# A change to a kernel

A Trainium2 kernel in raw Bass. Each change is traced through the code before it is run; then its result is given, and at the end why.

## The inputs

From the reference program:

~~~python
D_MODEL = 2048
BATCH = 1
SEQ = 256
DEPTH = 2
N_EVEN = (DEPTH + 1) // 2
N_ODD = DEPTH // 2
N_MEM = 256
ROPE_THETA = 500000.0
ROT_FRAC = 4
EPS = 1e-6
Q_BLOCK = 128
MLA_HEADS = 8
MLA_Q_RANK = 512
MLA_KV_RANK = 256
MLA_NOPE = 128
MLA_ROPE = 64
MLA_V = 128
MOBA_HEADS = 8
MOBA_DH = 128
MOBA_BLOCK = 256
MOBA_TOPK = 3
MOBA_QCHUNK = 32
SWA_HEADS = 16
SWA_KV_HEADS = 2
SWA_DH = 64
SWA_WINDOW = 128
DIL_HEADS = 6
DIL_DH = 128
DIL_PATTERNS = ((128, 1), (512, 4), (2048, 16))
MEM_HEADS = 4
MEM_DH = 128
MEMQ_W = MEM_HEADS * MEM_DH
EVEN_VW = MLA_HEADS * MLA_V + MOBA_HEADS * MOBA_DH + MEMQ_W
EVEN_SPLITS = (MLA_Q_RANK, MLA_KV_RANK, MLA_ROPE, 3 * MOBA_HEADS * MOBA_DH, MEMQ_W, EVEN_VW)
EVEN_IN = sum(EVEN_SPLITS)
ODD_VW = SWA_HEADS * SWA_DH + DIL_HEADS * DIL_DH + MEMQ_W
ODD_SPLITS = ((SWA_HEADS + 2 * SWA_KV_HEADS) * SWA_DH, 3 * DIL_HEADS * DIL_DH, MEMQ_W, ODD_VW)
ODD_IN = sum(ODD_SPLITS)
GRID_W = 64
CTX_LEN = 256
N_MIXERS = 2
N_LRU = (DEPTH + 1) // 2
def setup_inputs(seed=0):
    out = dict(first_inputs(seed))
    for name, value in second_inputs(seed + 1).items():
        if name != "x":
            out[name + "_2"] = value
    return out
def setup_inputs(seed=0):
    import zlib
    import numpy as np
    out = dict(_drawn_inputs(seed))
    spreads = {}
    factors = {'ev_norm_g': 8.0,
     'ev_q_norm_g': 8.0,
     'ev_kv_norm_g': 8.0,
     'ev_mem_norm_g': 8.0,
     'od_norm_g': 8.0,
     'od_sinks': 33.362,
     'od_mem_norm_g': 8.0,
     'final_norm_g': 2.807,
     'lru_conv_b_2': 3.117,
     'lru_gate_b_2': 25.695,
     'att_q_norm_2': 8.0,
     'att_k_norm_2': 8.0,
     'att_lambda_2': 6.981,
     'att_subln_2': 4.822}
    for name, (base, spread) in spreads.items():
        noise = np.random.default_rng([zlib.crc32(name.encode()), seed]).standard_normal(out[name].shape)
        drawn = base * np.exp(spread * noise) if base else spread * noise
        out[name] = __import__('jax').numpy.asarray(drawn.astype(out[name].dtype))
    for name, factor in factors.items():
        out[name] = (out[name] * factor).astype(out[name].dtype)
    return out
~~~

## The kernel

This version passes the check below. Parts that the changes do not touch are left out, as marked.

~~~python
import math
from contextlib import ExitStack
import numpy as np
import concourse.bass as bass
from concourse import mybir
F32 = mybir.dt.float32
F32R = mybir.dt.float32r
ACT = mybir.ActivationFunctionType
ALU = mybir.AluOpType
AX = mybir.AxisListType.X
P = 128
SEQ = 256
D = 2048
KT = D // P
TT = SEQ // P
EPS = 1e-6
NEG = -1e30
MLA_HEADS, MLA_QR, MLA_KVR, NOPE, ROPE, MLA_DV = 8, 512, 256, 128, 64, 128
MOBA_HEADS, DH = 8, 128
MEM_HEADS = 4
MEMW = MEM_HEADS * DH
EV_VW = MLA_HEADS * MLA_DV + MOBA_HEADS * DH + MEMW
EV_CKV = MLA_QR
EV_KPE = EV_CKV + MLA_KVR
# ... lines 25 to 34 left out
OD_QD = OD_VC + SWA_KV * SWA_DH
OD_KD = OD_QD + DIL_HEADS * DH
OD_VD = OD_KD + DIL_HEADS * DH
OD_QM = OD_VD + DIL_HEADS * DH
OD_GATE = OD_QM + MEMW
OD_VW = SWA_HEADS * SWA_DH + DIL_HEADS * DH + MEMW
OD_IN = OD_GATE + OD_VW
# ... lines 42 to 47 left out
CHUNK = 512
SLOTS = 4
UNIT = 2 * CHUNK
CONSTS = {}
def _lay_consts():
    at = 0
# ... lines 54 to 63 left out
        at, width = CONSTS[name]
# ... lines 65 to 100 left out
for _t, _tile in enumerate(VECTORS):
    _row = 0
    for _name, _, _n in _tile:
# ... lines 104 to 115 stand in the diff
    for _u in range(_n):
# ... lines 117 to 127 stand in the diff
        self.q, self.k, self.v, self.gate, self.y0 = q, k, v, gate, y0
        self.mask, self.scale = mask, scale
        self.mod_layer, self.mod_chunk0, self.mod0 = mod_layer, mod_chunk0, mod0
        self.mem, self.sink = mem, sink
EV_Y_B = MLA_HEADS
EV_Y_M = MLA_HEADS + MOBA_HEADS
OD_Y_D = SWA_HEADS * SWA_DH // P
OD_Y_M = OD_Y_D + DIL_HEADS
SC128, SC64 = DH ** -0.5, SWA_DH ** -0.5
MEM_EV = Heads("mem_ev", 0, 2, "plain", EV_QM, 0, MEMW, EV_GATE + EV_Y_M * P, EV_Y_M, None, SC128, 0, 0, 0, mem=0)
# ... lines 138 to 149 stand in the diff
    with ctx:
        def sb(name, shape, dtype=F32, owner=ctx):
            return owner.enter_context(nc.sbuf_tensor(name, shape, dtype))
        def sem(name):
            return ctx.enter_context(nc.semaphore(name))
        PS = ctx.enter_context(nc.psum_tensor("ps", [P, 8, CHUNK], F32))
        X = sb("x_res", [P, TT, D])
        CST = sb("consts", [P, NCONST_ALL])
        GT = sb("vectors_t", [P, VEC_COL[-1]])
        CS = sb("cond_t", [P, 4 * KT + P], F32R)
        MODT = sb("mod_t", [P, 2, 48, 2])
        BC = sb("bcast", [P, 272])
        ST = sb("stats", [P, 9, 4])
        HS = sb("head_stats", [P, 2, 16])
        SC = sb("scalars", [P, 512])
# ... lines 165 to 179 left out
        BUF = sb("second_block", [P, 17536])
        FTH = sb("features_hi", [P, KT, 2 * SEQ], F32R)
        FTL = sb("features_lo", [P, KT, 2 * SEQ], F32R)
        def const(name):
            at, width = CONSTS[name]
# ... lines 185 to 187 left out
        def vec(name, k=0, n=1):
            return GT[:, VEC_AT[name] + k:VEC_AT[name] + k + n]
        def at(v, i=None, per=0):
            return v if i is None else i * per + v
# ... lines 192 to 197 left out
        ident = const("ident")
        SUBG, QG, KG, SINK = BC[:, 0:128], BC[:, 128:192], BC[:, 192:256], BC[:, 256:272]
        MKV = MKVB[:].rearrange("p (l t c) -> p l t c", l=2, t=TT)
        HE = HB[:, 0:TT * EV_W].rearrange("p (t c) -> p t c", c=EV_W)
        HO = HB[:, 0:TT * OD_IN].rearrange("p (t c) -> p t c", c=OD_IN)
        MEMX = MEMB[:].rearrange("p (t d) -> p t d", t=TT)
        GR = GRB[:].rearrange("p (v c) -> p v c", c=P)
        HQ = AR[:, 0:TT * EV_LAT].rearrange("p (t c) -> p t c", c=EV_LAT)
        LV, LVP = AR[:, 2048:2304], AR[:, 2304:2432]
        COND = AR[:, 2432:2464].rearrange("p (k v) -> p k v", v=2)
# ... lines 208 to 213 stand in the diff
        KS = a_ks.rearrange("p (a t c) -> p a t c", a=2, t=TT)
        QKT = a_qkt.rearrange("p (a c) -> p a c", a=2)
        QRT = a_qrt.rearrange("p (a c) -> p a c", a=2)
# ... lines 217 to 223 stand in the diff
        FG = BUF[:, 12288:12288 + D]
        TMP_B = BUF[:, 14336:16384].rearrange("p (j c) -> p j c", j=4)
        YL = BUF[:, 0:KT * 2 * SEQ].rearrange("p (k s) -> p k s", s=2 * SEQ)
        l_xc, l_gw, l_ri, SG, l_hs, LAF, LWF = carve(BUF, 8192, (1024, 1024, 2048, 512, 1024, 1024, 1024))
        XC = l_xc.rearrange("p (b c s) -> p b c s", b=2, c=2)
        GW = l_gw.rearrange("p (b j d) -> p b j d", b=2, j=4)
# ... lines 230 to 238 left out
        SQX, SQL, SQC = (SC[:, j:j + 8].rearrange("p (t c) -> p t c", t=TT) for j in (72, 56, 64))
        MSC = SC[:, 440:504]
        G_LAT, G_CTX, G_ATT = BUF[:, 12288:14336], BUF[:, 14336:16384], BUF[:, 0:D]
        ONES = BUF[:, 17408:17536]
        def DIAG(j):
            first = (16384 if j < 8 else D) + (j % 2) * 512
            return BUF[:, first:first + 512].rearrange("p (k d) -> p k d", k=4)
        d_qk, d_v, d_g, d_y, d_qkt, d_e, d_pt, d_os = carve(BUF, 0, (3072, 2048, 1024, 4096, 3072, 2048, 1024, 1024))
        RQK = d_qk.rearrange("p (t c) -> p t c", t=6)
        RV = d_v.rearrange("p (t c) -> p t c", t=4)
        RG = d_g.rearrange("p (t c) -> p t c", t=2)
        DYT = d_y.rearrange("p (k s) -> p k s", s=SEQ)
# ... lines 251 to 257 left out
        DYH, DYL = FTH[:, :, 0:SEQ], FTL[:, :, 0:SEQ]
# ... lines 259 to 262 left out
        s_hi, s_lo, s_lop, s_wused = map(sem, ("weights_hi", "weights_lo_by_vector", "weights_lo_by_gpsimd", "weight_units_used"))
        s_vt, s_vec, s_cond, s_cs = map(sem, ("vectors_transposed", "vectors_ready", "cond_hi", "cond_ready"))
        s_sq, s_sqc, s_ms, s_rt, s_rs = map(sem, ("squares_summed", "chunk_squares_summed", "mean_square", "root_taken", "rstd_ready"))
        s_xn, s_xt, s_tmp, s_xh, s_xl = map(sem, ("rows_normalized", "rows_transposed", "features_scaled", "features_hi", "features_lo"))
        s_ge, s_rh, s_re = map(sem, ("chunk_evicted", "residual_gated", "residual_added"))
        s_rope, s_kpe, s_kpt = map(sem, ("rope_done", "kpe_transposed", "kpe_ready"))
# ... lines 269 to 273 left out
        s_mods, s_modt, s_modb, s_modd, s_msc = map(sem, ("mod_rows_ready", "mod_transposed", "mod_biased", "mod_ready", "mod_scale_ready"))
        s_dve = sem("vector_step")
        s_lam, s_exl, s_ltab, s_xf = map(sem, ("lru_decay_ready", "lru_exp_ready", "lru_table_ready", "x_final"))
        SQUARED = np.cumsum([2, 2, 4, 2, 2, 0, 2]).tolist()
# ... lines 278 to 281 left out
        s_yhi, s_ylo = map(sem, ("y_hi", "y_lo"))
# ... lines 283 to 297 left out
        def landed(U, i=None, per=0):
            return at(16 * (U // SLOTS + 1), i, 16 * per // SLOTS)
        def lo_made(U, i=None, per=0, turns=0):
# ... lines 301 to 305 left out
        def _(sp):
# ... lines 307 to 317 left out
            def unit(U, w, k0, nk, col, n, i=None, per=0):
                dst = RA[:, U % SLOTS, 0:nk * n].rearrange("p (k n) -> p k n", k=nk)
                cols = col if i is None else sp.snap(col)
                if U + per >= SLOTS:
                    sp.wait_ge(*lo_made(U + per - SLOTS, i, per, 1 if per else 0))
                src = w.rearrange("(k p) n -> p k n", p=P)[:, k0:k0 + nk, bass.ds(cols, n)]
                sp.dma_start(dst, src).then_inc(s_w[U % SLOTS], 16)
            def chunks(stage, w, col0, count, n=CHUNK, kt=KT, behind=None):
                per = -(-kt // 2)
                for c in range(count):
                    for u in range(per):
                        unit(UNIT0[stage] + c * per + u, w, u * 2, min(2, kt - u * 2), col0 + c * CHUNK, n)
                        if behind is not None and c * per + u == SLOTS - 1:
                            behind()
# ... lines 332 to 338 left out
            def rest_of_inputs():
                sp.dma_start(X[:], t["x"].rearrange("b (t p) d -> p (b t) d", p=P)).then_inc(s_x, 16)
# ... lines 341 to 349 left out
            chunks("uq", t["ev_w_uq"][0], 0, 3, kt=4)
            chunks("ukv", t["ev_w_ukv"][0], 0, 4, kt=2)
# ... lines 352 to 361 stand in the diff
            def lru_units(i):
                loop = i is not None
                for b in range(2):
                    n = sp.snap(i * 2 + b) if loop else b
                    for part in range(2):
                        for half in range(2):
                            U = UNIT0["lru_in"] + b * 4 + part * 2 + half
# ... lines 369 to 399 left out
        def _(pe):
            def split_ready(U, i=None, per=0):
                pe.wait_ge(*lo_made(U, i, per))
            def multiply(U, k0, nk, kt, n, tiles, x, i=None, per=0, hold=None):
                split_ready(U, i, per)
                wh, wl = (W[:, U % SLOTS, 0:nk * n].rearrange("p (k n) -> p k n", k=nk) for W in (WH, WL))
                for k in range(k0, k0 + nk):
                    for m, bank in tiles:
                        if hold is not None and k == k0 and m == hold[0]:
                            pe.wait_ge(*hold[1])
                        xh, xl = x(k, m)
                        for j, (a, w) in enumerate(((xh, wh), (xh, wl), (xl, wh))):
                            mm = pe.matmul(PS[:, bank, 0:n], a, w[:, k - k0, :], start=(k == 0 and j == 0), stop=(k == kt - 1 and j == 2))
                mm.then_inc(s_wused, 1)
# ... lines 414 to 417 left out
            def chunk(stage, c, kt, n, x, i=None, per=0, step=0):
                g = CHUNK0[stage] + c
                if g >= 2:
                    pe.wait_ge(s_ge, at(g - 1, i, step))
                product(stage, c, kt, n, [(m, 2 * (g % 2) + m) for m in range(TT)], x, i, per)
            def residual(stage, kt):
                for c in range(4):
                    if c >= 2:
                        pe.wait_ge(s_re, RES0[stage] + c - 1)
                    product(stage, c, kt, CHUNK, [(m, 2 * (c % 2) + m) for m in range(TT)], xt)
            def xt(k, m):
                cols = slice(k * SEQ + m * P, k * SEQ + (m + 1) * P)
                return ATH[:, cols], ATL[:, cols]
            fills = [0]
            def to_features(rows, first=0, count=8, before=None):
                for j in range(first, first + count):
                    q = fills[0]
                    if q >= 4:
                        pe.wait_ge(s_tmp, q - 3)
                    if before is not None:
                        before(j)
                    for k in range(2):
                        for tt in range(TT):
                            col = (k * TT + tt) * P
                            mm = pe.transpose(PS[:, 4 + q % 4, col:col + P], rows(tt, 2 * j + k), ident)
                    mm.then_inc(s_xt, 1)
                    fills[0] += 1
            def tiles_of(rows):
# ... lines 446 to 465 stand in the diff
                mod = "mod_" + h.name
                with pe.Fori(0, h.turns) as i:
                    n = lambda a, plus: i * 2 + (h.n0 + a + plus)
                    pair = h.kind == "swa"
                    for a in range(1 if pair else 2):
# ... lines 471 to 473 left out
                        for tt in range(TT):
                            mm = pe.transpose(PS[:, 2 + a, SEQ + tt * P:SEQ + (tt + 1) * P], KS[:, a, tt, :], ident)
                        if h.kind == "mla":
                            for tt in range(TT):
                                mm = pe.transpose(PS[0:ROPE, 6 + a, tt * P:(tt + 1) * P], QS[:, a, tt, NOPE:NOPE + ROPE], ident)
                        mm.then_inc(s_t1, 2 if pair else 1)
                    fill_mod(mod, range(0, 2), i)
                    for a in range(2):
# ... lines 482 to 486 left out
                        for tt in range(TT):
                            mla = h.kind == "mla"
                            mm = pe.matmul(PS[:, 6 + a, tt * SEQ:(tt + 1) * SEQ], qk[:, tt * P:(tt + 1) * P], qk[:, SEQ:2 * SEQ],
# ... lines 490 to 521 left out
                    for a in range(1 if pair else 2):
# ... lines 523 to 525 left out
                        mm.then_inc(s_yt, 2 if pair else 1)
# ... lines 527 to 530 left out
            for v, rows in enumerate(VEC_ROWS):
                mm = pe.transpose(PS[:, 0, v * P:v * P + rows], GR[0:rows, v, :], ident[0:rows, 0:rows])
            mm.then_inc(s_vt, 1)
# ... lines 534 to 550 left out
            to_features(tiles_of(X), 4, 4)
            chunk("mkv1", 1, KT, CHUNK, mem1)
# ... lines 553 to 573 stand in the diff
                chunk("ukv", c, 2, CHUNK, lambda k, m: xt(k + 4, m))
# ... lines 575 to 581 stand in the diff
            to_features(tiles_of(X), before=x_complete("ev_out"))
            features_ready()
# ... lines 584 to 595 stand in the diff
            pe.wait_ge(s_re, RES0["lru_out"])
            pe.wait_ge(s_xn, 1)
# ... lines 598 to 600 left out
            with pe.Fori(0, KT // 2) as i:
                for b in range(2):
                    n = lambda plus: i * 2 + (b + plus)
                    pe.wait_ge(s_xc, n(1))
                    for part in range(2):
                        if part:
                            pe.wait_ge(s_gs, n(1))
                        for half in range(2):
                            U = UNIT0["lru_in"] + b * 4 + part * 2 + half
                            split_ready(U, i, 8)
                            features_ready(0 if half else 4)
                            for k in range(8):
                                w = slice(k * P, (k + 1) * P)
                                kk = half * 8 + k
                                for j, (W, x) in enumerate(((WH, FTH), (WH, FTL), (WL, FTH))):
                                    mm = pe.matmul(PS[:, part * 2 + b, :], W[:, U % SLOTS, w], x[:, kk, :],
                                                   start=(kk == 0 and j == 0), stop=(kk == KT - 1 and j == 2))
                            mm.then_inc(s_wused, 1)
# ... lines 619 to 640 left out
            product("lru_out", 0, KT, CHUNK, all_tiles(0), lru_y)
# ... lines 642 to 645 left out
            product("lru_out", 1, KT, CHUNK, all_tiles(1), ft)
            for c in range(2, 4):
                pe.wait_ge(s_re, RES0["lru_out"] + c - 1)
                product("lru_out", c, KT, CHUNK, all_tiles(c), ft)
# ... lines 650 to 672 left out
                multiply(UNIT0["att_in"] + 32 + u, 2 * v, 2, KT, CHUNK, tiles, ft, i, 32, hold)
# ... lines 674 to 703 left out
            def weights_values(i, s):
# ... lines 705 to 708 left out
                for kt in range(4):
                    mm = pe.matmul(PS[:, 7, 0:P], DPT[:, s % 2, kt * P:(kt + 1) * P], RV[:, kt, j * P:(j + 1) * P],
                                   start=(kt == 0), stop=(kt == 3))
                mm.then_inc(s_e11, 1)
            def y_transposes(i, bank):
                pe.wait_ge(s_oy, i + 1)
                for j in range(4):
                    for tt in range(TT):
                        col = (j % 2 * TT + tt) * P
                        mm = pe.transpose(PS[:, bank + j // 2, col:col + P], OS[:, tt, j * P:(j + 1) * P], ident)
                mm.then_inc(s_dyt, 1)
# ... lines 720 to 731 left out
            to_features(tiles_of(XN), 0, 4)
            lat = fills[0] - 4
# ... lines 734 to 739 stand in the diff
                    pe.wait_ge(s_xn, 4)
                if u >= 4:
# ... lines 742 to 785 left out
        def _(act):
# ... lines 787 to 796 left out
            def his(stage, units, n=UNIT, i=None, per=0):
                for u in units:
                    hi(UNIT0[stage] + u, n, i, per)
            def squares(r, rows, junk):
                for j, row in enumerate(rows):
                    if SQUARED[r] - len(rows) + j:
                        act.wait_ge(s_sq, SQUARED[r] - len(rows) + j)
                    act.activation(junk[:, 0:row.shape[-1]], row, ACT.Square, accum_out=ST[:, r, j:j + 1]).then_inc(s_sq, 1)
            sums = [0]
            def chunk_squares(tiles, sums_of, c, junk):
                for tt in range(TT):
                    if sums[0]:
                        act.wait_ge(s_sqc, sums[0])
                    act.activation(junk, tiles[:, tt, c * CHUNK:(c + 1) * CHUNK], ACT.Square, accum_out=sums_of[:, tt, c:c + 1]).then_inc(s_sqc, 1)
                    sums[0] += 1
            def root(r, n):
                act.wait_ge(s_ms, r + 1)
                act.activation(ST[:, r, 0:n], ST[:, r, 0:n], ACT.Sqrt).then_inc(s_rt, 1)
            fills = [0]
            def scale_features(scale, shift, tmp, first=0, count=8):
                for j in range(first, first + count):
                    q = fills[0]
                    fills[0] += 1
                    act.wait_ge(s_xt, q + 1)
                    if q >= 4:
                        act.wait_ge(s_xl, q - 3)
                    for k in range(2):
                        ins = act.activation(tmp[:, q % 4, k * SEQ:(k + 1) * SEQ], PS[:, 4 + q % 4, k * SEQ:(k + 1) * SEQ], ACT.Identity,
                                             scale=scale(2 * j + k), bias=0.0 if shift is None else shift(2 * j + k))
                    ins.then_inc(s_tmp, 1)
            def evict(stage, c, dest, r, j0=0, n=CHUNK, silu=False, i=None, step=0):
                g = CHUNK0[stage] + c
                act.wait_ge(s_wused, at(multiplied(stage, c), i, 8 * step))
                for m in range(TT):
                    ins = act.activation(dest(m), PS[:, 2 * (g % 2) + m, 0:n], ACT.Silu if silu else ACT.Copy,
                                         scale=ST[:, r, j0 + m:j0 + m + 1])
                ins.then_inc(s_ge, 1)
# ... lines 834 to 903 left out
            narrow = 2 * (EV_LAT - EV_CKV)
# ... lines 905 to 910 left out
            def to_rows(H, c, i=None):
                return lambda m: H[:, m, c * CHUNK:(c + 1) * CHUNK] if i is None else H[:, m, bass.ds(i * 1024 + c * CHUNK, CHUNK)]
            def split_and_evict(stage, H, c, r, silu, i=None):
# ... lines 914 to 921 stand in the diff
                for c in range(7, 9):
# ... lines 923 to 934 stand in the diff
            uq = lambda c: (lambda m: HE[:, m, EV_QA + c * CHUNK:EV_QA + (c + 1) * CHUNK])
            ukv = lambda c: (lambda m: HE[:, m, EV_KVA + c * CHUNK:EV_KVA + (c + 1) * CHUNK])
# ... lines 937 to 949 left out
            act.wait_ge(s_re, RES0["od_out"])
# ... lines 951 to 954 left out
            with act.Fori(0, 4) as i:
                for c in range(2):
                    split_and_evict("od_b", HO, c, 3, False, i)
            with act.Fori(0, 1) as i:
# ... lines 959 to 968 stand in the diff
                head_loop(h)
# ... lines 970 to 977 stand in the diff
            root(4, 2)
            act.wait_ge(s_sq, SQUARED[4])
            for c, units in enumerate((range(18, 22), range(22, 31), range(31, 36))):
                his("od_out", units)
                act.wait_ge(s_re, RES0["od_out"] + c + 1)
                chunk_squares(X, SQX, c, BUF[:, 0:CHUNK])
            his("lru_in", range(0, 4))
            act.wait_ge(s_re, RES0["lru_out"])
# ... lines 986 to 992 left out
            for tt in range(TT):
                act.wait_ge(s_xf, tt + 1)
                if tt:
                    act.wait_ge(s_sq, SQUARED[6] - 1)
                act.activation(BUF[:, 0:D], X[:, tt, :], ACT.Square, accum_out=ST[:, 6, tt:tt + 1]).then_inc(s_sq, 1)
# ... lines 998 to 1001 left out
            def y_hi(first, count, dest, src):
                for k in range(first, first + count):
                    act.copy(dest[:, k, :], src[:, k, :]).then_inc(s_yhi, 1)
# ... lines 1005 to 1031 left out
            def gate_rows_out(dest, j, bank):
                act.wait_ge(s_gb, j + 1)
                act.copy(dest[:, j % 4 * CHUNK:(j % 4 + 1) * CHUNK], PS[:, bank, :]).then_inc(s_gbe, 1)
# ... lines 1035 to 1038 left out
            act.dma_start(CX, t["ctx_2"].rearrange("b (t p) d -> p (b t) d", p=P)).then_inc(s_cx2, 16)
# ... lines 1040 to 1043 left out
            def lru_squares(c):
                act.wait_ge(s_re, RES0["lru_out"] + c + 1)
                chunk_squares(X, SQL, c, BUF[:, 7680:8192])
                chunk_squares(CX, SQC, c, BUF[:, 7680:8192])
            for c in range(2, 4):
                his("lru_out", range(8 * c, 8 * c + 8))
# ... lines 1050 to 1057 stand in the diff
                for u in units:
                    hi(UNIT0["att_in"] + 32 + u if not isinstance(i, int) else UNIT0["att_in"] + 32 * (i + 1) + u, UNIT,
                       None if isinstance(i, int) else i, 32)
            def take_chunk(i, part, dest, tiles, bank, silu=False):
                act.wait_ge(s_wused, i * 32 + (UNIT0["att_in"] + 32 + 8 * part + 8))
# ... lines 1063 to 1065 left out
            def exponentials(i, s):
                act.wait_ge(s_e4, i * 8 + (s + 1))
                for c in range(2):
                    ins = act.activation(DE[:, s % 2, c, :], PS[:, 4 + c, :], ACT.Exp, bias=NM[:, s % 2, c:c + 1],
                                         accum_out=LS[:, s % 2, c:c + 1])
# ... lines 1071 to 1111 left out
            with act.Fori(0, GROUPS - 1) as i:
                exponentials(i, 0)
                for s in range(8):
# ... lines 1115 to 1117 left out
                        exponentials(i, s + 1)
                    att_hi(i, [2 * s + 5])
                    if s == 3:
# ... lines 1121 to 1128 stand in the diff
                if s < 7:
                    exponentials(last, s + 1)
                his("att_out", [j + 4 for j in OUT_FILL[s][1:]])
# ... lines 1132 to 1144 left out
        def _(dve):
# ... lines 1146 to 1150 left out
            def lo(U, n=UNIT, i=None, per=0):
                dve.wait_ge(s_hi, at(U + 1, i, per))
                dve.tensor_tensor(out=WL[:, U % SLOTS, 0:n], in0=RA[:, U % SLOTS, 0:n], in1=WH[:, U % SLOTS, 0:n].bitcast(F32),
                                  op=ALU.subtract).then_inc(s_lo, 1)
            def los(stage, units, n=UNIT, i=None, per=0):
                for u in units:
                    lo(UNIT0[stage] + u, n, i, per)
            def mean_square(r, widths):
                dve.wait_ge(s_sq, SQUARED[r])
                first = 0
                for n, width in widths:
                    ins = dve.tensor_scalar(ST[:, r, first:first + n], ST[:, r, first:first + n], 1.0 / width, EPS, ALU.mult, ALU.add)
                    first += n
                ins.then_inc(s_ms, 1)
# ... lines 1165 to 1168 left out
            def rstd(r, n):
                dve.wait_ge(s_rt, r + 1)
                dve.reciprocal(ST[:, r, 0:n], ST[:, r, 0:n]).then_inc(s_rs, 1)
            fills = [0]
            def split_features(dest_hi, dest_lo, tmp, first=0, count=8):
                for j in range(first, first + count):
                    q = fills[0]
                    fills[0] += 1
                    dve.wait_ge(s_tmp, q + 1)
# ... lines 1178 to 1182 left out
                    dve.tensor_tensor(out=dest_lo(j), in0=src, in1=h.bitcast(F32), op=ALU.subtract).then_inc(s_xl, 1)
            def rope(x, table, rot, heads):
# ... lines 1185 to 1196 left out
                dve.sem_inc(s_rope, 1)
            def residual_add(stage, c):
                dve.wait_ge(s_wused, multiplied(stage, c))
                for m in range(TT):
# ... lines 1201 to 1215 stand in the diff
            def head_loop(h):
                H = HE if h in EV_LOOPS else HO
                def modulation_lo(i, units):
                    for u in units:
                        U = UNIT0["mod_" + h.name] + u
# ... lines 1221 to 1341 left out
            los("ev_a", range(8, 16), 2 * (EV_LAT - EV_CKV))
            los("ev_b", range(8))
# ... lines 1344 to 1369 stand in the diff
                if c:
                    los("ev_out", range(10 * c, 10 * c + 4))
# ... lines 1372 to 1381 left out
            dve.wait_ge(s_ge, CHUNK0["od_b"] + 6)
            rope(lambda tt: HO[:, tt, 0:OD_VC].rearrange("p (h c) -> p h c", c=SWA_DH)[:, :, 0:16], "r16", 16, 18)
# ... lines 1384 to 1397 stand in the diff
                    j = 2 * l + w
                    dve.scalar_tensor_tensor(out=MSC[:, 16 * j:16 * j + 16], in0=MODT[:, l, KT:2 * KT, w], scalar=1.0,
                                             in1=vec("norm_g_2", 16 * l, 16), op0=ALU.add, op1=ALU.mult).then_inc(s_msc, 1)
            def normalized(dest, rows, r):
                dve.wait_ge(s_rs, r + 1)
# ... lines 1403 to 1409 stand in the diff
            los("od_out", range(18, 22))
            residual_add("od_out", 1)
# ... lines 1412 to 1432 left out
            def conv(n, b):
                dve.wait_ge(s_wused, n(0) * 4 + (UNIT0["lru_in"] + 2))
# ... lines 1435 to 1467 left out
            def y_lo(first, count, dest_hi, dest_lo, src, base):
                for k in range(first, first + count):
                    dve.wait_ge(s_yhi, base + k + 1)
                    dve.tensor_tensor(out=dest_lo[:, k, :], in0=src[:, k, :], in1=dest_hi[:, k, :].bitcast(F32),
                                      op=ALU.subtract).then_inc(s_ylo, 1)
# ... lines 1473 to 1492 left out
            def gate_diagonals(j, layer, w):
                if j >= 2:
                    dve.wait_ge(s_gb, j - 1)
# ... lines 1496 to 1504 stand in the diff
                for m in range(len(tiles)):
                    ins = dve.tensor_tensor(out=scratch[:, m * CHUNK:(m + 1) * CHUNK], in0=PS[:, bank + m, :], in1=gates[m][:, cols], op=ALU.mult)
                ins.then_inc(s_rh, 1)
                dve.wait_ge(s_rh, q + 1 - RES0["lru_out"])
                for m in range(len(tiles)):
# ... lines 1510 to 1518 stand in the diff
            for j in range(2, 8):
                gate_diagonals(j, 0, j // 4)
# ... lines 1521 to 1523 left out
            for c in range(2, 4):
                los("lru_out", range(8 * c, 8 * c + 4))
# ... lines 1526 to 1533 stand in the diff
            split_features(part(FTH, 1), part(FTL, 1), TMP_B)
            rstd(8, 2)
# ... lines 1536 to 1646 left out
                assert done[0] == PER_HEADS
                projections_behind(i, True)
# ... lines 1649 to 1656 stand in the diff
                    maxima(last, s + 1)
                    combine(last, s + 1, link)
# ... lines 1659 to 1684 left out
        def _(pool):
            def stage_heads(h):
                H = HE if h in EV_LOOPS else HO
                wq = NOPE + ROPE if h.kind == "mla" else P
                wk = NOPE + MLA_DV if h.kind == "mla" else P
                with pool.Fori(0, h.turns) as i:
# ... lines 1691 to 1703 left out
                    for u in range(8):
                        if LO_BY[UNIT0["mod_" + h.name] + u][0]:
                            weights_lo(UNIT0["mod_" + h.name] + u, i)
            def weights_lo(U, i=None):
# ... lines 1708 to 1723 stand in the diff
            def block_vectors(b, n):
                pool.tensor_copy(BV[:, b, :], LTAB[:, n, :] if isinstance(n, int) else LTAB[:, bass.ds(n, 1), :].squeeze(1)).then_inc(s_bv, 1)
            def lru_ix(b, i=None):
                pool.wait_ge(s_sg, at(b + 2, i, 2))
# ... lines 1728 to 1765 left out
~~~

## The check

Each version is built for the chip and then run in the instruction-level simulator with its race detector on. The run must end, and the outputs must be finite and agree with the reference within bounds. A version can fail by a data race, a semaphore race, a deadlock, NaN or inf, wrong values, a read of memory that it has not written, or a refusal by the build. The simulator fills memory that was never written with NaN and refuses most reads of bytes that still belong to an earlier tile.

## Change 1, to the kernel above

~~~diff
--- before.py
+++ after.py
@@ -104,12 +104,12 @@
         VEC_AT[_name] = VEC_COL[_t] + _row
         _row += _n
 STAGES = (("mkv0", 16), ("mkv1", 16), ("ev_a", 16), ("ev_b", 96), ("mod_mem_ev", 16), ("mod_moba", 32), ("uq", 6), ("ukv", 4),
-          ("mod_mla", 32), ("ev_out", 40), ("od_b", 96), ("od_c", 8), ("mod_swa0", 32), ("mod_swa1", 32), ("mod_dil", 24),
-          ("mod_mem_od", 16), ("mod_last", 8), ("od_out", 36), ("lru_in", 64), ("lru_out", 32), ("att_in", 128), ("att_out", 32))
+          ("mod_mla", 32), ("ev_out", 40), ("od_b", 96), ("od_c", 16), ("mod_swa0", 32), ("mod_swa1", 32), ("mod_dil", 24),
+          ("mod_mem_od", 16), ("od_out", 36), ("lru_in", 64), ("lru_out", 32), ("att_in", 128), ("att_out", 32))
 UNIT0 = {}
 LO_BY = []
 def by_gpsimd(stage, u):
-    return stage == "lru_in" or (stage.startswith("mod_") and stage != "mod_last" and u % 8 in (4, 5, 6))
+    return stage == "lru_in" or (stage.startswith("mod_") and u % 8 in (4, 5, 6))
 _made = [0, 0]
 for _name, _n in STAGES:
     UNIT0[_name] = len(LO_BY)
@@ -117,11 +117,11 @@
         _pool = by_gpsimd(_name, _u)
         LO_BY.append((_pool, _made[_pool]))
         _made[_pool] += 1
-CHUNK_UNITS = {name: 8 for name, _ in STAGES} | {"uq": 2, "ukv": 1, "ev_out": 10, "od_out": 9}
+CHUNK_UNITS = {name: 8 for name, _ in STAGES} | {"uq": 2, "ukv": 1, "od_c": 16, "ev_out": 10, "od_out": 9}
 def multiplied(stage, c):
     return UNIT0[stage] + (c + 1) * CHUNK_UNITS[stage]
 CHUNK0 = {"mkv0": 0, "mkv1": 2, "ev_a": 4, "ev_b": 6, "uq": 18, "ukv": 21, "od_b": 25, "od_c": 37}
-RES0 = {"ev_out": 0, "od_out": 4, "lru_out": 8, "att_out": 12}
+RES0 = {"ev_out": 0, "od_out": 4, "lru_out": 8, "att_out": 13}
 class Heads:
     def __init__(self, name, n0, turns, kind, q, k, v, gate, y0, mask, scale, mod_layer, mod_chunk0, mod0, mem=None, sink=None):
         self.name, self.n0, self.turns, self.kind = name, n0, turns, kind
@@ -138,12 +138,13 @@
 MOBA = Heads("moba", 4, 4, "plain", EV_QKV, EV_QKV + 1024, EV_QKV + 2048, EV_GATE + EV_Y_B * P, EV_Y_B, "causal", SC128, 0, 2, 2)
 MLA = Heads("mla", 12, 4, "mla", EV_QA, EV_KVA, EV_KVA + NOPE, EV_GATE, 0, "causal", (NOPE + ROPE) ** -0.5, 0, 6, 6)
 SWA = [Heads(f"swa{j}", 20 + 8 * j, 4, "swa", 512 * j, OD_KC + 64 * j, OD_VC + 64 * j, OD_GATE + 512 * j, 4 * j, "swa", SC64,
-             1, 4 * j, 10 + 4 * j, sink=8 * j) for j in range(2)]
-DIL = Heads("dil", 36, 3, "plain", OD_QD, OD_KD, OD_VD, OD_GATE + OD_Y_D * P, OD_Y_D, "dil", SC128, 1, 8, 18)
-MEM_OD = Heads("mem_od", 42, 2, "plain", OD_QM, 0, MEMW, OD_GATE + OD_Y_M * P, OD_Y_M, None, SC128, 0, 10, 21, mem=1)
+             1, 4 * j, 11 + 4 * j, sink=8 * j) for j in range(2)]
+DIL = Heads("dil", 36, 3, "plain", OD_QD, OD_KD, OD_VD, OD_GATE + OD_Y_D * P, OD_Y_D, "dil", SC128, 1, 8, 19)
+MEM_OD = Heads("mem_od", 42, 2, "plain", OD_QM, 0, MEMW, OD_GATE + OD_Y_M * P, OD_Y_M, None, SC128, 0, 10, 22, mem=1)
 EV_LOOPS = (MEM_EV, MOBA, MLA)
 OD_LOOPS = (*SWA, DIL, MEM_OD)
 N_HEADS = 46
+MOD_ALONE = 10
 N_MOD = 24
 def build(nc, t, consts, out):
     ctx = ExitStack()
@@ -208,6 +209,7 @@
         CSV = CS[:, 0:4 * KT].rearrange("p (k v) -> p k v", v=4)
         JUNK_A = AR[:, 3072:3072 + D]
         TMP_X = AR[:, 0:2048].rearrange("p (j c) -> p j c", j=4)
+        JUNK_LAT = AR[:, 1664:2176]
         TMP_LAT = AR[:, 3072:5120].rearrange("p (j c) -> p j c", j=4)
         a_qs, a_ks, a_qkt, a_qrt, KPT, a_s, a_pt, a_ys = carve(AR, 0, (768, 512, 1024, 512, 256, 1024, 1024, 512))
         QS = a_qs.rearrange("p (a t c) -> p a t c", a=2, t=TT)
@@ -217,7 +219,7 @@
         S = a_s.rearrange("p (a t c) -> p a t c", a=2, t=TT)
         PT = a_pt.rearrange("p (a c) -> p a c", a=2)
         YS = a_ys.rearrange("p (a t c) -> p a t c", a=2, t=TT)
-        ROT_A, ROT_B = a_s[:, 0:512], a_s[:, 512:1024]
+        ROT_A, ROT_B = AR[:, 4608:5120], AR[:, 5120:5632]
         MODS_EV, MODS_OD = HB[:, TT * EV_W:TT * EV_W + CHUNK], a_qrt
         NM, LS, RL, ES, SN = (HS[:, :, j:j + 2] for j in (0, 2, 4, 6, 8))
         XN, CN, CX = (BUF[:, j * TT * D:(j + 1) * TT * D].rearrange("p (t d) -> p t d", t=TT) for j in range(3))
@@ -352,10 +354,11 @@
             mod_loop(MLA)
             chunks("ev_out", t["ev_w_out"][0], 0, 4, kt=EV_VW // P)
             chunk_loop("od_b", t["od_w_in"][0], 0, OD_IN // CHUNK)
-            chunks("od_c", t["od_w_in"][0], OD_IN // CHUNK * CHUNK, 1, n=OD_IN % CHUNK)
+            for u in range(KT // 2):
+                unit(UNIT0["od_c"] + 2 * u, t["od_w_in"][0], 2 * u, 2, OD_IN // CHUNK * CHUNK, OD_IN % CHUNK)
+                unit(UNIT0["od_c"] + 2 * u + 1, t["mod_w_2"][1], 2 * u, 2, 11 * CHUNK, CHUNK)
             for h in OD_LOOPS:
                 mod_loop(h)
-            chunks("mod_last", t["mod_w_2"][1], 11 * CHUNK, 1)
             chunks("od_out", t["od_w_out"][0], 0, 4, kt=OD_VW // P)
             gwv = t["lru_gate_w_2"][0].rearrange("d g n c e -> c d g n e")
             lw = t["lru_w_in_2"][0]
@@ -446,20 +449,20 @@
                 return lambda tt, k: rows[:, tt, k * P:(k + 1) * P]
             def features_ready(ahead=0):
                 pe.wait_ge(s_xl, fills[0] - ahead)
-            def fill_mod(stage, units, i=None):
+            def fill_mod(stage, units, i=None, step=1, bank=0):
                 for u in units:
-                    U = UNIT0[stage] + u
-                    split_ready(U, i, 8)
+                    U = UNIT0[stage] + step * u + step - 1
+                    split_ready(U, i, 0 if i is None else 8)
                     for k in range(2 * u, 2 * u + 2):
                         for W in (WH, WL):
-                            mm = pe.matmul(PS[:, 0, :], CS[:, 4 * k:4 * k + P], W[:, U % SLOTS, k % 2 * CHUNK:(k % 2 + 1) * CHUNK],
+                            mm = pe.matmul(PS[:, bank, :], CS[:, 4 * k:4 * k + P], W[:, U % SLOTS, k % 2 * CHUNK:(k % 2 + 1) * CHUNK],
                                            start=(k == 0 and W is WH), stop=(k == KT - 1 and W is WL))
                     mm.then_inc(s_wused, 1)
-            def turn_mod(m, rows, i=None):
+            def turn_mod(m, rows, i=None, bank=1):
                 pe.wait_ge(s_mods, at(m + 1, i, 1))
                 pe.wait_ge(s_modd, at(m + 1, i, 1))
                 for j in range(4):
-                    mm = pe.transpose(PS[:, 1, j * P:(j + 1) * P], rows[:, j * P:(j + 1) * P], ident)
+                    mm = pe.transpose(PS[:, bank, j * P:(j + 1) * P], rows[:, j * P:(j + 1) * P], ident)
                 mm.then_inc(s_modt, 1)
             def head_loop(h):
                 H = HE if h in EV_LOOPS else HO
@@ -553,21 +556,26 @@
             features_ready()
             chunk("ev_a", 0, KT, CHUNK, xt)
             chunk("ev_a", 1, KT, EV_LAT - EV_CKV, xt)
-            with pe.Fori(0, 6) as i:
-                for c in range(2):
+            for c in range(2):
+                chunk("ev_b", c, KT, CHUNK, xt)
+            pe.wait_ge(s_ge, CHUNK0["ev_b"])
+            to_features(tiles_of(HQ), 0, 3)
+            pe.wait_ge(s_rope, 1)
+            pe.wait_ge(s_xl, fills[0] - 3)
+            for tt in range(TT):
+                mm = pe.transpose(PS[0:ROPE, 7, tt * P:(tt + 1) * P], HQ[:, tt, EV_KPE:EV_KPE + ROPE], ident)
+            mm.then_inc(s_kpe, 1)
+            with pe.Fori(0, 5) as i:
+                for c in range(2, 4):
                     chunk("ev_b", c, KT, CHUNK, xt, i, 16, 2)
             pe.wait_ge(s_ge, CHUNK0["uq"])
-            pe.wait_ge(s_rope, 1)
-            to_features(tiles_of(HQ), 0, 3)
-            for tt in range(TT):
-                mm = pe.transpose(PS[0:ROPE, 3, tt * P:(tt + 1) * P], HQ[:, tt, EV_KPE:EV_KPE + ROPE], ident)
-            mm.then_inc(s_kpe, 1)
-            features_ready()
             pe.wait_ge(s_kpt, 1)
+            pe.wait_ge(s_tmp, fills[0])
             pe.wait_ge(s_cs, 1)
             head_loop(MEM_EV)
             head_loop(MOBA)
             pe.wait_ge(s_modd, MLA.mod0 + 1)
+            features_ready()
             for c in range(3):
                 chunk("uq", c, 4, CHUNK, xt)
             for c in range(4):
@@ -575,7 +583,7 @@
             pe.wait_ge(s_ge, CHUNK0["od_b"])
             head_loop(MLA)
             pe.wait_ge(s_ye, 20 + 2)
-            pe.wait_ge(s_modd, SWA[0].mod0 + 1)
+            pe.wait_ge(s_modd, MOD_ALONE + 1)
             residual("ev_out", EV_VW // P)
             def x_complete(stage):
                 return lambda j: pe.wait_ge(s_re, RES0[stage] + j // 2 + 1)
@@ -584,12 +592,15 @@
             with pe.Fori(0, 6) as i:
                 for c in range(2):
                     chunk("od_b", c, KT, CHUNK, xt, i, 16, 2)
-            chunk("od_c", 0, KT, OD_IN % CHUNK, xt)
+            pe.wait_ge(s_ge, CHUNK0["od_c"] - 1)
+            for u in range(KT // 2):
+                multiply(UNIT0["od_c"] + 2 * u, 2 * u, 2, KT, OD_IN % CHUNK, [(m, 2 + m) for m in range(TT)], xt)
+                fill_mod("od_c", [u], None, 2, 4)
+            turn_mod(MOD_ALONE, MODS_OD, None, 5)
             pe.wait_ge(s_ge, CHUNK0["od_c"] + 1)
+            pe.wait_ge(s_modd, MOD_ALONE + 2)
             for h in OD_LOOPS:
                 head_loop(h)
-            fill_mod("mod_last", range(8))
-            turn_mod(N_MOD - 1, MODS_OD)
             pe.wait_ge(s_ye, N_HEADS + 2)
             pe.wait_ge(s_modd, N_MOD + 1)
             residual("od_out", OD_VW // P)
@@ -734,6 +745,8 @@
             for u in range(8):
                 if u < 4:
                     to_features(tiles_of(XN), 4 + u, 1)
+                if u == 0:
+                    pe.wait_ge(s_re, RES0["att_out"])
                 pe.wait_ge(s_xl, lat + u + 1)
                 att_unit(-1, u)
                 if u == 4:
@@ -914,8 +927,18 @@
                 his(stage, range(8 * c + 8, 8 * c + 12), i=i, per=16)
                 evict(stage, c, to_rows(H, c, i), r, silu=silu, i=i, step=2)
                 his(stage, range(8 * c + 12, 8 * c + 16), i=i, per=16)
-            with act.Fori(0, 3) as i:
-                for c in range(2):
+            split_and_evict("ev_b", HE, 0, 1, False)
+            his("ev_b", range(16, 20))
+            act.wait_ge(s_ge, CHUNK0["ev_b"])
+            for j, (first, end) in enumerate(((0, MLA_QR), (0, MLA_QR), (EV_CKV, EV_KPE), (EV_CKV, EV_KPE))):
+                act.wait_ge(s_sq, SQUARED[1] + j)
+                act.activation(JUNK_LAT[:, 0:end - first], HQ[:, j % 2, first:end], ACT.Square, accum_out=ST[:, 2, j:j + 1]).then_inc(s_sq, 1)
+            evict("ev_b", 1, to_rows(HE, 1), 1)
+            scale_features(lambda k: vec("ev_q_norm_g", k) if k < 4 else vec("ev_kv_norm_g", k - 4), None, TMP_LAT, 0, 3)
+            his("ev_b", range(20, 24))
+            root(2, 4)
+            with act.Fori(0, 2) as i:
+                for c in range(2, 4):
                     split_and_evict("ev_b", HE, c, 1, False, i)
             split_and_evict("ev_b", HE, 6, 1, False)
             with act.Fori(0, 2) as i:
@@ -923,12 +946,6 @@
                     split_and_evict("ev_b", HE, c, 1, True, i)
             his("mod_mem_ev", range(0, 4))
             evict("ev_b", 11, to_rows(HE, 11), 1, silu=True)
-            act.wait_ge(s_rope, 2)
-            squares(2, [HQ[:, j % 2, lo:hi_] for j, (lo, hi_) in enumerate(((0, MLA_QR), (0, MLA_QR), (EV_CKV, EV_KPE), (EV_CKV, EV_KPE)))],
-                    JUNK_A)
-            act.wait_ge(s_sq, SQUARED[2])
-            scale_features(lambda k: vec("ev_q_norm_g", k) if k < 4 else vec("ev_kv_norm_g", k - 4), None, TMP_LAT, 0, 3)
-            root(2, 4)
             head_loop(MEM_EV)
             head_loop(MOBA)
             act.wait_ge(s_rs, 3)
@@ -959,10 +976,12 @@
                 for c in range(8, 10):
                     split_and_evict("od_b", HO, c, 3, True, i)
             split_and_evict("od_b", HO, 10, 3, True)
-            narrow = 2 * (OD_IN % CHUNK)
-            his("od_c", range(0, 4), narrow)
+            def od_c_his(units):
+                for u in units:
+                    his("od_c", [u], UNIT if u % 2 else 2 * (OD_IN % CHUNK))
+            od_c_his(range(0, 4))
             evict("od_b", 11, to_rows(HO, 11), 3, silu=True)
-            his("od_c", range(4, 8), narrow)
+            od_c_his(range(4, 16))
             his("mod_swa0", range(0, 4))
             evict("od_c", 0, lambda m: HO[:, m, OD_IN // CHUNK * CHUNK:OD_IN], 3, n=OD_IN % CHUNK, silu=True)
             for h in OD_LOOPS:
@@ -970,8 +989,7 @@
             act.wait_ge(s_ys, N_HEADS)
             act.dma_start(CX, t["ctx_2"].rearrange("b (t p) d -> p (b t) d", p=P)).then_inc(s_ctx, 16)
             act.dma_start(FG, t["final_norm_g"].unsqueeze(0).to_broadcast([P, D])).then_inc(s_fg, 16)
-            his("mod_last", range(4, 8))
-            his("od_out", range(0, 13))
+            his("od_out", range(4, 13))
             act.wait_ge(s_ctx, 16)
             squares(4, token_tiles(CX), BUF[:, 0:D])
             his("od_out", range(13, 18))
@@ -1050,8 +1068,11 @@
                 lru_squares(c - 2)
             his("att_in", range(0, 4))
             lru_squares(2)
-            lru_squares(3)
+            act.wait_ge(s_re, RES0["lru_out"] + 4)
+            chunk_squares(X, SQL, 3, BUF[:, 7680:8192])
             root(7, 2)
+            act.wait_ge(s_re, RES0["lru_out"] + 5)
+            chunk_squares(CX, SQC, 3, BUF[:, 7680:8192])
             scale_features(mod_scale(2), mod_shift(1, 0), TMP_B)
             root(8, 2)
             def att_hi(i, units):
@@ -1121,8 +1142,9 @@
                         take_chunk(i, 0, RQK[:, 4:6, :], 2, 0)
                 projections_behind(i, True)
             last = GROUPS - 1
+            y_hi(0, 2, DYH, DYT)
             exponentials(last, 0)
-            y_hi(0, 4, DYH, DYT)
+            y_hi(2, 2, DYH, DYT)
             for s in range(8):
                 his("att_out", [OUT_FILL[s][0] + 4])
                 weights_out(last, s)
@@ -1201,15 +1223,15 @@
                     x = X[:, m, c * CHUNK:(c + 1) * CHUNK]
                     ins = dve.tensor_tensor(out=x, in0=PS[:, 2 * (c % 2) + m, :], in1=x, op=ALU.add)
                 ins.then_inc(s_re, 1)
-            def mod_rows(stage, rows, i=None):
-                dve.wait_ge(s_wused, at(UNIT0[stage] + 8, i, 8))
-                dve.tensor_copy(rows[0:4, :], PS[0:4, 0, :]).then_inc(s_mods, 1)
-            def mod_columns(m, layer, c, i=None):
+            def mod_rows(stage, rows, i=None, units=8, bank=0):
+                dve.wait_ge(s_wused, at(UNIT0[stage] + units, i, 8))
+                dve.tensor_copy(rows[0:4, :], PS[0:4, bank, :]).then_inc(s_mods, 1)
+            def mod_columns(m, layer, c, i=None, bank=1):
                 dve.wait_ge(s_modt, at(m + 1, i, 1))
                 first = at(4 * c, i, 4)
                 bias = GT[:, bass.ds(first + (VEC_AT["mod_b_2"] + 48 * layer), 4)]
                 to = MODT[:, layer, bass.ds(first, 4), :]
-                rows = PS[:, 1, :].rearrange("p (k w) -> p k w", w=P)
+                rows = PS[:, bank, :].rearrange("p (k w) -> p k w", w=P)
                 dve.tensor_tensor(out=to, in0=rows[:, :, 0:2], in1=bias.unsqueeze(2).to_broadcast([P, 4, 2]), op=ALU.add).then_inc(s_modb, 1)
                 dve.wait_ge(s_modb, at(m + 1, i, 1))
                 dve.tensor_tensor(out=to, in0=rows[:, :, 2:4], in1=to, op=ALU.add).then_inc(s_modd, 1)
@@ -1344,26 +1366,30 @@
             dve.wait_ge(s_consta, 16)
             dve.wait_ge(s_ge, CHUNK0["ev_b"])
             rope(lambda tt: HQ[:, tt, EV_KPE:EV_KPE + ROPE].unsqueeze(1), "mla", ROPE, 1)
-            with dve.Fori(1, 6) as i:
+            los("ev_b", range(8, 20))
+            mean_square(2, [(2, MLA_QR), (2, MLA_KVR)])
+            dve.wait_ge(s_kpe, 1)
+            dve.tensor_copy(KPT[0:ROPE, :], PS[0:ROPE, 7, 0:SEQ]).then_inc(s_kpt, 1)
+            los("ev_b", range(20, 24))
+            rstd(2, 4)
+            with dve.Fori(3, 6) as i:
                 los("ev_b", range(8), i=i, per=8)
             dve.wait_ge(s_ge, CHUNK0["ev_b"] + 4)
             rope(lambda tt: HE[:, tt, EV_QKV:EV_QKV + 2048].rearrange("p (h c) -> p h c", c=DH)[:, :, 0:32], "r32", 32, 16)
             with dve.Fori(6, 12) as i:
                 los("ev_b", range(8), i=i, per=8)
             los("mod_mem_ev", range(0, 4))
+            dve.wait_ge(s_wused, multiplied("ev_b", 11))
             split_features(x_hi, x_lo, TMP_LAT, 0, 3)
-            dve.wait_ge(s_kpe, 1)
-            dve.tensor_copy(KPT[0:ROPE, :], PS[0:ROPE, 3, 0:SEQ]).then_inc(s_kpt, 1)
-            mean_square(2, [(2, MLA_QR), (2, MLA_KVR)])
-            rstd(2, 4)
+            dve.wait_ge(s_ge, CHUNK0["uq"])
             head_loop(MEM_EV)
             head_loop(MOBA)
             los("uq", range(4, 6))
             los("ukv", range(4))
-            los("mod_mla", range(4))
             dve.wait_ge(s_ge, CHUNK0["ukv"])
             rope(lambda tt: HE[:, tt, EV_QA:EV_KVA].rearrange("p (h c) -> p h c", c=NOPE + ROPE)[:, :, NOPE:NOPE + ROPE],
                  "mla", ROPE, MLA_HEADS)
+            los("mod_mla", range(4))
             head_loop(MLA)
             link(dve.memset(MODS_OD, 0.0))
             for c in range(4):
@@ -1384,14 +1410,14 @@
             rope(lambda tt: HO[:, tt, OD_QD:OD_VD].rearrange("p (h c) -> p h c", c=DH)[:, :, 0:32], "r32", 32, 12)
             with dve.Fori(8, 12) as i:
                 los("od_b", range(8), i=i, per=8)
-            los("od_c", range(8), 2 * (OD_IN % CHUNK))
+            for u in range(16):
+                los("od_c", [u], UNIT if u % 2 else 2 * (OD_IN % CHUNK))
+            mod_rows("od_c", MODS_OD, None, 16, 4)
+            mod_columns(MOD_ALONE, 1, 11, None, 5)
             los("mod_swa0", range(4))
             dve.wait_ge(s_ge, CHUNK0["od_c"] + 1)
             for h in OD_LOOPS:
                 head_loop(h)
-            los("mod_last", range(4, 8))
-            mod_rows("mod_last", MODS_OD)
-            mod_columns(N_MOD - 1, 1, 11)
             dve.wait_ge(s_modd, N_MOD + 1)
             for l in range(2):
                 for w in range(2):
@@ -1403,7 +1429,7 @@
                 for tt in range(TT):
                     ins = dve.tensor_scalar(dest[:, tt, :], rows[:, tt, :], ST[:, r, tt:tt + 1], None, ALU.mult)
                 ins.then_inc(s_xn, 1)
-            los("od_out", range(0, 13))
+            los("od_out", range(4, 13))
             residual_add("od_out", 0)
             los("od_out", range(13, 18))
             mean_square(4, [(2, D)])
@@ -1496,9 +1522,9 @@
                 for k in range(4):
                     ins = dve.tensor_scalar(DIAG(j)[:, k, :], ident, MODT[:, layer, 2 * KT + 4 * (j % 4) + k, w:w + 1], None, ALU.mult)
                 ins.then_inc(s_dg, 1)
-            def gated_residual(stage, c, used, tiles, gates, bank, rows, scratch):
+            def gated_residual(stage, c, used, tiles, gates, bank, rows, scratch, again=0):
                 cols = slice(c * CHUNK, (c + 1) * CHUNK)
-                q = RES0[stage] + c
+                q = RES0[stage] + c + again
                 dve.wait_ge(s_wused, used)
                 dve.wait_ge(s_gbe, rows)
                 dve.wait_ge(s_re, q)
@@ -1510,9 +1536,10 @@
                     x = tiles[m][:, cols]
                     ins = dve.tensor_tensor(out=x, in0=scratch[:, m * CHUNK:(m + 1) * CHUNK], in1=x, op=ALU.add)
                 ins.then_inc(s_re, 1)
-            def lru_residual(c):
-                gated_residual("lru_out", c, multiplied("lru_out", c), [CX[:, 0, :], CX[:, 1, :], X[:, 0, :], X[:, 1, :]], [G_CTX, G_CTX, G_LAT, G_LAT], 4 * ((c + 1) % 2),
-                               8, BUF[:, 0:2048])
+            def lru_residual(c, first=0, count=4, again=0):
+                tiles = [CX[:, 0, :], CX[:, 1, :], X[:, 0, :], X[:, 1, :]][first:first + count]
+                gated_residual("lru_out", c, multiplied("lru_out", c), tiles, [G_CTX, G_CTX, G_LAT, G_LAT][first:first + count],
+                               4 * ((c + 1) % 2) + first, 8, BUF[:, 0:2048], again)
             for j in range(2):
                 gate_diagonals(j, 0, 0)
             los("lru_out", range(6, 12))
@@ -1526,8 +1553,9 @@
                 lru_residual(c - 1)
                 los("lru_out", range(8 * c + 4, 8 * c + 8))
             los("att_in", range(0, 4))
-            lru_residual(3)
+            lru_residual(3, 2, 2)
             mean_square_of_chunks(7, SQL, 8 * TT + 3 * TT)
+            lru_residual(3, 0, 2, 1)
             rstd(7, 2)
             normalized(XN, X, 7)
             mean_square_of_chunks(8, SQC, 12 * TT)
@@ -1649,8 +1677,9 @@
             last = GROUPS - 1
             link, done = linker(s_dstep, last, PER_HEADS)
             maxima(last, 0)
+            y_lo(0, 2, DYH, DYL, DYT, KT)
             combine(last, 0, link)
-            y_lo(0, 4, DYH, DYL, DYT, KT)
+            y_lo(2, 2, DYH, DYL, DYT, KT)
             for s in range(8):
                 los("att_out", [OUT_FILL[s][0] + 4])
                 if s < 7:
@@ -1708,16 +1737,16 @@
                 pool.wait_ge(s_hi, at(U + 1, i, 8))
                 pool.tensor_tensor(out=WL[:, U % SLOTS, :], in0=RA[:, U % SLOTS, :], in1=WH[:, U % SLOTS, :].bitcast(F32),
                                    op=ALU.subtract).then_inc(s_lop, 1)
-            pool.wait_ge(s_ge, CHUNK0["uq"])
+            pool.wait_ge(s_ge, CHUNK0["ev_b"] + 7)
             pool.wait_ge(s_kpt, 1)
             pool.wait_ge(s_ms, 3)
             stage_heads(MEM_EV)
             pool.wait_ge(s_rope, 2)
             stage_heads(MOBA)
-            pool.wait_ge(s_ge, CHUNK0["od_b"])
+            pool.wait_ge(s_ge, CHUNK0["ukv"] + 1)
             pool.wait_ge(s_rope, 3)
             stage_heads(MLA)
-            pool.wait_ge(s_ge, CHUNK0["od_c"] + 1)
+            pool.wait_ge(s_ge, CHUNK0["od_b"] + 6)
             pool.wait_ge(s_rope, 5)
             for h in OD_LOOPS:
                 stage_heads(h)
~~~

### Trace

1. Hunks in order.
 - Tables: `od_c` 8→16 units, `mod_last` removed, `CHUNK_UNITS["od_c"]`=16, `RES0["att_out"]` 12→13.
 - Mod indices of SWA, DIL and MEM_OD rise by one; `MOD_ALONE`=10.
 - `JUNK_LAT` is AR 1664:2176; `ROT_A/ROT_B` move to AR 4608:5632.
 - SP interleaves `od_c` with mod weights.
 - PE: `fill_mod`/`turn_mod` gain step and bank; latent transposes move behind `ev_b` chunk 1, kpe goes to bank 7; `od_c` uses banks 2–5; a wait on `s_re` is added.
 - ACT: latent squares and scaling move early; `od_c_his`; `lru_squares(3)` is split; `y_hi` is split.
 - DVE: the matching `los`, kpe copy, `mean_square(2)`, `mod_rows`/`mod_columns` with banks, split `lru_residual(3)`, split `y_lo`.
 - Pool: three earlier start thresholds.

2. Units. 8+8 becomes 16 for `od_c`, so `mod_swa0` starts 8 later and `od_out` starts where it did. All starts stay multiples of 4, so `U % SLOTS` holds. `od_c` lo parts are all made by DVE. `los("od_c", [u], ...)` covers 16 units, `od_c_his` covers 0–3 and 4–15, and SP issues 2u and 2u+1 for u=0..7. Widths: OD_IN=6400, remainder 256, so even units are 512 wide and odd ones 1024; ACT and DVE agree.

3. Mod order. MEM_EV takes 0,1; MOBA 2–5; MLA 6–9; alone 10; SWA 11–18; DIL 19–21; MEM_OD 22,23. That is 24. `turn_mod(10)` needs `s_mods`≥11 (tenth loop gave 10, `mod_rows` gives 11) and `s_modd`≥11, already required by `MOD_ALONE + 1`. `mod_columns` brings 12, which PE awaits before the loops. Column 11 of layer 1 is still written once; MEM_OD writes layer 0 columns 10, 11.

4. PSUM in `od_c`. Chunk g=37 uses banks 2,3; PE waits `s_ge`≥36, so g=35 has been evicted. ACT may still read g=36 in banks 0,1, which PE does not touch. Mod sums use bank 4 and transposes bank 5. Do feature readers remain there? `features_ready()` preceded `od_b`, so both banks are drained. Each bank holds one accumulation group, opened by its own `start`, so interleaving clears no foreign bits.

5. Could `od_c` lock up? ACT: his 0–3, evict 11, his 4–15, his `mod_swa0` 0–3, evict `od_c`. DVE: 16 los, `mod_rows` at `s_wused`≥UNIT0+16, then `s_modt`≥11. PE multiplies all 16 without needing evict 11, then turns. No edge returns, so it runs. `MODS_OD` was zeroed after the MLA loop, before its rows 0–3 are written.

6. Removed `mod_last`: only units 4–7 had explicit his/los, so the MEM_OD loop looks ahead by four. Those four are now `od_out` 0–3, full width (2 by 512), and both engines now start at 4. `ev_out` after MLA shows the same handover: `los` for a chunk's first four units are explicit only `if c`. The loop body is left out, but the counts meet.

7. Early latents on PE. Are banks 4–7 free? Features before are 16 for memory and 8 for x, so q=24,25,26 use banks 4,5,6 and kpe uses 7. Waits are `s_tmp`≥21..23 and `s_xl`≥24, so bank 7 of q=23 has been read. `ev_b` chunks 0,1 use banks 0–3. HQ is complete at `s_ge`≥6, and kpe is read after `s_rope`≥1. The loop then does c=2,3 for i=0..4: chunks 2 to 11, with first wait `s_ge`≥7 and last ≥16.

8. ACT and DVE around it. ACT: his 8–11, evict 0, his 12–19, squares at `s_sq` 4,5,6,7 (ending at SQUARED[2]=8), evict 1, scale, his 20–23, `root(2,4)`. DVE: rope, los 8–19, `mean_square(2)`, kpe copy, los 20–23, `rstd`. ACT's hi 20 needs PE to use unit 16, whose lo is among 8–19; PE gets there after rope and kpe. The root needs `s_ms`≥3, given before los 20. No cycle. ACT then covers c=2,3,4,5 in two trips, then 6; DVE covers i=3..5, units 24–47. Nothing is skipped.

9. Is `JUNK_LAT` on live bytes? HQ ends at 2·832=1664. It overlaps TMP_X's slot 3, whose reader finished before `ev_a`. It overlaps `LV` (2048:2304). The printed ACT, DVE and Pool code from here to MEM_EV has no use of LV, and AR 1280:2304 becomes QKT there. Any DVE use precedes `los("ev_b", range(8))`; the squares follow PE's use of lo 8–15, which comes later on DVE. Ordered.

10. ROT at 4608:5632. TMP_LAT slots 0,1,2 are 3072:4608; q=24..26 never touch slot 3. So rope 2 cannot disturb latents awaiting the split. Rope 3 overlays PT and YS of MOBA's last turn: it waits `s_ge`≥21, and PE runs `uq` after those reads. Ropes 4 and 5 come after PE passed the MLA loop. The latent split waits for `multiplied("ev_b", 11)`, so x features are no longer read when overwritten, and PE calls `features_ready()` before `uq`. DVE writes the scores of MEM_EV into S only after its split, so S and PT come later.

11. Pool starts. MEM_EV at `s_ge`≥13: QM is `ev_b` chunk 6, done at 13. QS/KS overlay HQ; its readers are closed by `s_kpt` (PE) and `s_ms`≥3 (ACT). MLA at ≥22: Q needs three `uq` chunks (21) and heads 0,1 need `ukv` chunk 0 (22); later turns follow PE past 25, if the unprinted wait in `stage_heads` frees QS by turn. OD at ≥31: SWA columns end at 1280, chunk 2; `s_rope`≥5 closes the ropes. DVE's moved `los("mod_mla")` is not needed by `uq` or `ukv`, so the rope ahead of it is not blocked.

12. Split residual. `s_re`: 9,10,11, then q=11 gives 12, q=12 gives 13. `s_rh` is awaited at 4 and 5, then `att_out` 13+c+1−8=6+c, matching. Banks: X is 2,3 (`0 + first`), CX 0,1. `s_sqc`: 8 for SQX, 12 for c=0..2, 2 for X: 22=11·TT; with CX 24. ACT's root(7) needs only the first half. XN covers BUF 0:2048 scratch, but normalization follows both halves on DVE. TMP_B covers G_CTX; ACT waits RES0+5 first. PE waits 13 before `att_unit` uses low banks.

13. Split `y_hi`. It writes DYH = FTH before `exponentials(last, 0)`, so is PE still projecting from FTH? Explicit `att_out` his start at 4, so 0–3 were converted in the loop, and that slot reuse needs `s_wused` for `att_in` 124–127, the last projections. DVE follows through `s_yhi`≥KT+k+1; ACT has no wait there that depends on DVE. DYT rows 0,1 belong to group 0; their writer's lines are left out.

14. Weighing: no fault was found. The riskiest accesses are the early write of FTH, closed by the slot waits inferred in step 13, and ROT beside TMP_LAT, closed by q%4 in 0..2. Unprinted waits in `stage_heads` and `projections_behind` leave some doubt. The forecast is a pass.

Verdict before the run: it passes the check (chance of passing: 83 in 100).

### Result

The version passed the check.

## Why change 1 passed

A near version deadlocked:

~~~text
DeadlockException: Deadlock detected!
simulate(): machine quiescent with 18 timeline(s) still parked — deadlock:
  core 0 I-10106: parked on SemWait { wait: SyncWait { sync_type: semaphore, id: 117, ant_name: Some("weight_units_used"), wait_mode: sem_ge_imm, wait_value: Some(235), wait_reg: None }, receive_overhead_ns: 8 }
  core 0 I-13157: parked on SemWait { wait: SyncWait { sync_type: semaphore, id: 114, ant_name: Some("weights_hi"), wait_mode: sem_ge_imm, wait_value: Some(239), wait_reg: None }, receive_overhead_ns: 7 }
[cut]
~~~

From that version to this one:

~~~diff
--- before.py
+++ after.py
@@ -584,5 +584,5 @@
             head_loop(MLA)
             pe.wait_ge(s_ye, 20 + 2)
-            pe.wait_ge(s_modd, SWA[0].mod0 + 1)
+            pe.wait_ge(s_modd, MOD_ALONE + 1)
             residual("ev_out", EV_VW // P)
             def x_complete(stage):
~~~

The easiest place to break was PE's wait between `head_loop(MLA)` and `residual("ev_out", ...)`. `turn_mod(m)` waits `s_modd` ≥ m + 1 and `mod_columns(m)` raises it by one. MLA's last m is 9, so the count then stands at 11. `pe.wait_ge(s_modd, MOD_ALONE + 1)` asks for 11 and is met.

The near version kept `SWA[0].mod0 + 1`. With `mod0` now 11, that is 12. The twelfth comes only from `mod_columns(MOD_ALONE, 1, 11, None, 5)`, after PE's `turn_mod` behind `od_b`, which PE cannot reach. In the kernel before the change `mod0` was 10, so the same expression asked for 11.

The message agrees. The stages before `ev_out` sum to 234 units. A wait for `weight_units_used` ≥ 235 needs the first `ev_out` unit multiplied, likely for reuse of its slot by unit 238. `weights_hi` ≥ 239 is the lo of unit 238. Both stand behind a PE that never entered `residual("ev_out", ...)`; PE's own entry is not in the printed part, so that link is likely. The rule comes from the code: a wait must not need an increment that only later work of the waiting engine enables.

On a chip. No chip run of this version is shown, and a pass in the simulator leaves that open.

The trace in hindsight. The forecast was right. Step 3 holds the deciding numbers, 11 required and 12 only after `mod_columns`, but it never shows that MLA's last turn brings `s_modd` to 11 before PE's wait; it takes the threshold as given. Step 2 is false: "All starts stay multiples of 4". `UNIT0` is 198 for `ukv`, 202 for `mod_mla`, 234 for `ev_out`, 370 for `od_c` and 386 for `mod_swa0`; all leave 2. The slot argument survives because the move is 8 and the loops step by 8, 16 or 32. Step 5 is wrong that PE multiplies all 16 units "without needing evict 11": `od_c_his(range(4, 16))` stands behind `evict("od_b", 11, ...)` on ACT, so PE needs ACT to pass it from unit 4 on. There is still no cycle, because that evict waits only for `od_b` units that PE has already multiplied. Steps 6, 11 and 13 rest partly on left-out loop bodies; the run settles their doubts for the simulator only.

To carry over. When one item is taken out of a numbered series and later indices shift, recompute every wait written through a shifted index, and check that the increments made before that wait reach it.
